# A change to a kernel

A Trainium2 kernel in raw Bass. Each change is traced through the code before it is run; then its result is given, and at the end why.

## The inputs

From the reference program:

~~~python
D_MODEL = 1024
BATCH = 1
SEQ = 256
DEPTH = 2
GRID_W = 64
CTX_LEN = 256
N_MIXERS = 4
Q_BLOCK = 128
ROPE_BASE = 10000.0
EPS = 1e-6
ADA_CHUNKS = 6
RET_HEADS = 4
RET_DK = D_MODEL // RET_HEADS
RET_DV = 2 * RET_DK
RET_CHUNK = 128
DIFF_HEADS = 8
DIFF_DH = D_MODEL // (2 * DIFF_HEADS)
DIFF_DV = 2 * DIFF_DH
NA_HEADS = 16
NA_DH = D_MODEL // NA_HEADS
NA_WIN_H = 8
NA_WIN_W = 16
MLA_HEADS = 16
MLA_Q_RANK = 256
MLA_KV_RANK = 128
MLA_NOPE = 64
MLA_ROPE = 32
MLA_V = 64
MLA_QK = MLA_NOPE + MLA_ROPE
FFN_HIDDEN = -(-8 * D_MODEL // (3 * 256)) * 256
N_MIXERS_2 = 2
D_FF = 4 * D_MODEL
CONV_WIDTH = 31
CONV_DIM = D_MODEL
MLSTM_INNER = 2 * D_MODEL
MLSTM_HEADS = 4
MLSTM_HEAD_DIM = MLSTM_INNER // MLSTM_HEADS
QKV_CONV_WIDTH = 5
CHUNK = 128
N_A = (DEPTH + 1) // 2
N_B = DEPTH // 2
ALPHA = (2 * DEPTH) ** 0.25
BETA = (8 * DEPTH) ** -0.25
LN_EPS = 1e-5
_drawn_inputs = setup_inputs
def setup_inputs(seed=0):
    out = dict(first_inputs(seed))
    for name, value in second_inputs(seed + 1).items():
        if name != "x":
            out[name + "_2"] = value
    return out
def setup_inputs(seed=0):
    import zlib
    import numpy as np
    out = dict(_drawn_inputs(seed))
    spreads = {}
    factors = {'ret_norm_g': 8.0,
     'diff_q_norm_g': 8.0,
     'diff_k_norm_g': 8.0,
     'diff_lambda': 8.0,
     'diff_subln_g': 24.052,
     'ada_b_2': 2.995,
     'conv_b_pw1_2': 8.0,
     'conv_b_dw_2': 8.0,
     'conv_ln_g_2': 35.719,
     'conv_ln_b_2': 41.824,
     'conv_b_pw2_2': 22.635,
     'ml_b_conv_2': 8.0,
     'ml_b_o_2': 26.115,
     'ml_gn_g_2': 28.546,
     'ml_skip_2': 28.586}
    for name, (base, spread) in spreads.items():
        noise = np.random.default_rng([zlib.crc32(name.encode()), seed]).standard_normal(out[name].shape)
        drawn = base * np.exp(spread * noise) if base else spread * noise
        out[name] = __import__('jax').numpy.asarray(drawn.astype(out[name].dtype))
    for name, factor in factors.items():
        out[name] = (out[name] * factor).astype(out[name].dtype)
    return out
~~~

## The kernel

This version passes the check below. Parts that the changes do not touch are left out, as marked.

~~~python
import math
from contextlib import ExitStack
import numpy as np
import concourse.bass as bass
from concourse import mybir
P = 128
D = 1024
LAT = 256
CTX = 256
TOK = LAT + CTX
DC = D // P
GRID_W = 64
# ... lines 13 to 28 left out
MLC = ML_INNER // P
# ... lines 30 to 42 left out
FIRST = {}
_n = 0
for _name, _count in PHASES:
    FIRST[_name] = _n
# ... lines 47 to 54 left out
UP = [("x", _t) for _t in range(5)]
# ... lines 56 to 66 left out
SLOTS = 4
LOOKAHEAD = SLOTS - 1
# ... lines 69 to 77 left out
              ("conv_ln_b", 8), ("b_pw2", 8), ("ln1_g", 16), ("ln1_b", 16), ("ln2_g", 16), ("ln2_b", 16),
              ("ml_b_conv", 16), ("ml_w_conv", 16 * ML_TAPS), ("gn_g", 16), ("skip", 16), ("b_gate", 1), ("gate_sel", 2 * 36),
              ("c_cols", 2 * DC), ("eps", 2)]
# ... lines 81 to 87 stand in the diff
          "lat_used": ("ada_pe_done", 1),
          "lat_std": ("ada_first0", 32),
          "lat_raw": ("ada_first1", 32),
# ... lines 91 to 148 left out
def program(nc, weights, ada, c_rows_d, x_t, ctx2_t, vecs_d, consts_d, ret_rope_d, ret_decay_d, diff_tab_d, lam_d,
# ... lines 150 to 154 left out
    AX = mybir.AxisListType
    MUL, ADD, SUB, MAX, MIN = ALU.mult, ALU.add, ALU.subtract, ALU.max, ALU.min
    ctx = ExitStack()
    with ctx:
        base = (nc.sbuf_base + 31) // 32 * 32
        def at(name, shape, offset, dt=F32):
            return nc.alloc_sbuf_tensor_at(name, shape, dt, offset=base + offset)
        K = 1024
        RAW = at("w_raw", [P, SLOTS, 1024], 0)
        WHI = at("w_hi", [P, SLOTS, 1024], 16 * K, F32R)
        WLO = at("w_lo", [P, SLOTS, 1024], 32 * K, F32R)
        X = at("x_res", [P, DC, TOK], 48 * K)
# ... lines 167 to 172 stand in the diff
        MOD = at("mod", [P, 4 * 2 * ADA_TILES], CONST_AT + 1024)
        VECS = at("vecs", [P, N_VEC], CONST_AT + 1024 + 1536)
        FUSE_AT = CONST_AT + 1024 + 1536 + 4 * ((N_VEC + 7) // 8 * 8)
# ... lines 176 to 184 left out
        AREA_B, AREA_E, AREA_F = (ada_area("b", H_AT), ada_area("e", ARENA + 44 * K), ada_area("f", ARENA + 64 * K))
# ... lines 186 to 193 left out
        DECAY_D = at("ret_decay", [P, 2, 2, 512], H_AT + 12 * K)
# ... lines 195 to 199 left out
        FHI = at("ffn_hi", [P, FFN_C, TOK], ARENA, F32R)
# ... lines 201 to 230 left out
                eng.wait_ge(S("tile_done"), FIRST[ph] + tile0 + DC // per)
# ... lines 232 to 245 left out
        def conv_rows(T, p, first, n=GRID_W):
            return T[:, p % CONV_RING, :].rearrange("p (r w) -> p r w", w=CONV_PITCH)[:, :, first:first + n]
        MHI = at("mlp_hi", [P, MLP_HALF_C, TOK], ARENA, F32R)
        MLO = at("mlp_lo", [P, MLP_HALF_C, TOK], ARENA + 32 * K, F32R)
# ... lines 250 to 267 left out
        MZ = at("ml_z", [P, MLC, LAT], ARENA + 64 * K)
# ... lines 269 to 285 left out
        XR = at("x_split", [P, DC, TOK], 48 * K, F32R)
        GSUM = at("ml_g_sum", [32, 2048], ARENA + 80 * K)
        GATE_ROWS = ((3, 4), (7, 2), (3, 4))
# ... lines 289 to 321 left out
        PS = [ctx.enter_context(nc.psum_tensor(f"bank{i}", [P, 512], F32)) for i in range(8)]
        sems = {}
        def S(name):
            held = SHARED[name][0] if name in SHARED else name
            if held not in sems:
                sems[held] = ctx.enter_context(nc.semaphore(held))
            return sems[held]
        def N(name, n):
            return (SHARED[name][1] if name in SHARED else 0) + n
# ... lines 331 to 341 left out
        def tmp(i, n=512):
            return TMP[:, 512 * i:512 * i + n]
# ... lines 344 to 367 left out
        def bank_ready(eng, ph, o, group=0):
# ... lines 369 to 372 left out
                eng.wait_ge(S("tile_done"), FIRST[ph] + COUNT[ph] // groups * (group + 1))
# ... lines 374 to 386 left out
        def _(sp):
# ... lines 388 to 395 left out
            sp.dma_start(RAW[:, LOOKAHEAD, :], weights[LOOKAHEAD]).then_inc(raw_full[LOOKAHEAD], 16)
# ... lines 397 to 400 left out
            def load_ada(g, slot, area):
                sp.dma_start(area[1][:, slot, :], ada[g + ADA_FIRST]).then_inc(ada_full[slot], 16)
# ... lines 403 to 413 left out
            def load_early_ada(ph, n_ada, g0, area, ahead=None):
                n0 = FIRST[ph] + SLOTS + LOOKAHEAD
                for t in range(COUNT[ph]):
                    if ahead is not None and t == COUNT[ph] - 2:
                        ahead()
                    slot = (n0 + t) % SLOTS
                    sp.wait_ge(S("w_lo_done"), t + (n0 + 1 - SLOTS))
                    sp.dma_start(RAW[:, slot, :], weights[t + n0]).then_inc(raw_full[slot], 16)
# ... lines 422 to 425 left out
            def load_phase(ph, n_ada=0, g0=0, area=None, goes_on=False, at_tile=0):
# ... lines 427 to 430 left out
                paired = n_ada if goes_on or not n_ada else n_ada - 4
                def step(t, s, with_ada):
                    slot = (n0 + s) % SLOTS
                    sp.wait_ge(S("w_lo_done"), t + (n0 + 1 - SLOTS))
                    sp.dma_start(RAW[:, slot, :], weights[t + n0]).then_inc(raw_full[slot], 16)
# ... lines 436 to 452 left out
            def next_rows():
                sp.wait_ge(S("ret_y_lo_done"), 16)
# ... lines 455 to 460 left out
            for slot in range(2):
                sp.wait_ge(S("raw_done"), DC + 4 + 2 * slot)
# ... lines 463 to 466 left out
            sp.wait_ge(S("tile_done"), FIRST["ffn0_out"])
# ... lines 468 to 492 left out
        def _(pool):
# ... lines 494 to 509 left out
            pool.wait_ge(S("tile_done"), FIRST["ffn0_out"] + COUNT["ffn0_out"])
# ... lines 511 to 529 left out
            pool.wait_ge(S("tile_done"), FIRST["ffn1_out"] + CTX2_AT + DC + 2)
            own(pool.memset(CIN[:, :, :], 0.0))
            def relu_lo(j, T):
                mlo, mhi = (MLO, MHI) if j == 0 else (MLO1, MHI1)
                for ph, _, done in MLP_PARTS[j]:
                    def tile(t, i, s, done=done):
                        pool.wait_ge(S("m_sq_done"), t + (done + 1))
                        pool.wait_ge(S("m_hi_done"), t + (done + 1))
# ... lines 538 to 543 left out
            pool.wait_ge(S("z_free"), MLC)
            pool.dma_start(z_spill, MZ[:, :, :]).then_inc(S("z_spilled"), 16)
# ... lines 546 to 564 left out
            pool.wait_ge(S("tile_done"), FIRST["ml_q"] + COUNT["ml_q"])
# ... lines 566 to 589 left out
        def _(pe):
            mm = nc.tensor.matmul
            def split_mm(out, lhs, rhs, start, stop):
                mm(out, lhs[0], rhs[0], start=start, stop=False)
                mm(out, lhs[0], rhs[1], start=False, stop=False)
# ... lines 595 to 600 stand in the diff
            def half_rows(g0, banks, m, j, between):
                for s in range(LOOKAHEAD):
                    pe.wait_ge(S("w_lo_done"), g0 + s + 1)
                for k in range(DC):
                    pe.wait_ge(S("lat_lo"), N("lat_lo", DC * j + k + 1))
                    for s in range(LOOKAHEAD):
                        split_mm(PS[banks[s]][:, L_COLS], w((g0 + s) % SLOTS, k * P, P),
                                 (HHI[:, k, L_COLS], HLO[:, k, L_COLS]), k == 0, k == DC - 1)
                    between(k)
                for k in range(DC):
                    pe.wait_ge(S("h_lo_done"), m * DC + k + 1)
                    for s in range(LOOKAHEAD):
                        last = split_mm(PS[banks[s]][:, C_COLS], w((g0 + s) % SLOTS, k * P, P),
                                        (HHI[:, k, C_COLS], HLO[:, k, C_COLS]), k == 0, k == DC - 1)
                        if k == DC - 1:
                            last.then_inc(S("tile_done"), 1)
            def half_cols(ph, hi, lo, ready, ready_base, bank_left, j, tail, steps, opening=0):
# ... lines 618 to 626 left out
                            last.then_inc(S("tile_done"), 1)
                ready_base = ready_base + opening
                for k in range(opening, n - tail):
                    slot = (g0 + k) % SLOTS
# ... lines 631 to 639 left out
                    last.then_inc(S("tile_done"), 1)
# ... lines 641 to 657 left out
                        last.then_inc(S("tile_done"), tail)
# ... lines 659 to 678 left out
            def ln_steps(i, j, xbase):
                if i == 1:
                    pe.wait_ge(S("lat_upd"), N("lat_upd", DC * (j + 1)))
                    for c in range(DC):
                        last = mm(PS[0][:, L_COLS], ONES[:, :], X[:, c, L_COLS], start=c == 0, stop=c == DC - 1)
                    last.then_inc(S("lat_sum"), 1)
                elif i >= 3:
                    lat_square_sum(i - 3, 1, j)
                if i == DC - 1:
                    for n in range(DC - 3, DC):
                        lat_square_sum(n, 1, j)
                    for c in range(DC):
                        pe.wait_ge(S("x_upd"), xbase + c + 1)
                        last = mm(PS[3][:, L_COLS], ONES[:, :], X[:, c, C_COLS], start=c == 0, stop=c == DC - 1)
                    last.then_inc(S("ln_sum_done"), 1)
            def ln_between(k, q):
                if 1 <= k < 5:
# ... lines 696 to 702 stand in the diff
                def tile(t, i, s):
                    slot, bank = (g0 + s) % SLOTS, s % 8
                    pe.wait_ge(S("w_lo_done"), t + (g0 + 1))
                    pe.wait_ge(S(free[s % kinds]), i * (body // kinds) + (granted + s // kinds + 1))
# ... lines 707 to 714 stand in the diff
                        pe.wait_ge(S("w_lo_done"), g0 + s + 1)
                    pe.wait_ge(S(free[s % kinds]), granted + s // kinds + 1)
                if upd0 is not None:
                    pe.wait_ge(S("x_upd"), upd0 + LOOKAHEAD)
                if half is not None:
                    half_rows(g0, range(LOOKAHEAD), m, *half)
# ... lines 721 to 728 stand in the diff
                    if at_first is not None:
                        at_first(s)
                    tile(s, 0, s)
                n = COUNT[ph] // body
                if n > 2:
                    with pe.Fori(1, n) as i:
                        for s in range(body):
                            tile(i * body + s, i, s)
                for t in range(n * body if n > 2 else body, COUNT[ph]):
                    tile(t, t // body, t % body)
            def gemm_cols(ph, T, hi, lo, ready, ready_base, bank_left=None):
                g0, n = FIRST[ph], COUNT[ph]
                for k in range(n):
                    slot = (g0 + k) % SLOTS
# ... lines 743 to 751 left out
                    last.then_inc(S("tile_done"), 1)
            def gemm_tokens(ph, group, n_k, hi, lo, n_t, bank0, first_wait, between):
                g0 = FIRST[ph] + group * n_k
                for k in range(n_k):
                    slot = (g0 + k) % SLOTS
# ... lines 757 to 766 left out
                    last.then_inc(S("tile_done"), 1)
# ... lines 768 to 811 left out
                        last.then_inc(S("tile_done"), 1)
# ... lines 813 to 889 left out
                        last.then_inc(S("tile_done"), 1)
# ... lines 891 to 976 left out
            def do_out(k, banks):
                slot = (FIRST["diff_out"] + k) % SLOTS
# ... lines 979 to 986 left out
                    last.then_inc(S("tile_done"), 1)
# ... lines 988 to 1005 left out
            for c in range(3, DC):
                square_sum(3, LAT, 0, c)
# ... lines 1008 to 1014 stand in the diff
            def pw1_bank(t):
                return 3 * (t // 2 % 2) + t % 2
            def conv_bank(p):
                return 3 * (p % 2) + 2
            def pw1_tile(t):
# ... lines 1020 to 1022 left out
                for k in range(DC):
                    last = split_mm(PS[pw1_bank(t)][:, :], w((FIRST["pw1"] + t) % SLOTS, k * P, P),
                                    (HHI[:, k, :], HLO[:, k, :]), k == 0, k == DC - 1)
                last.then_inc(S("tile_done"), 1)
            def conv_taps(p):
# ... lines 1028 to 1039 left out
                last.then_inc(S("conv_pe_done"), 1)
# ... lines 1041 to 1058 left out
                        last.then_inc(S("tile_done"), 1)
# ... lines 1060 to 1080 left out
            def tok_block(ph, hi, lo, half, s, t, stop):
                n_half = COUNT[ph] // 2
                slot = (FIRST[ph] + n_half * half + s) % SLOTS
# ... lines 1084 to 1089 left out
            def out_tokens(relu0, free0):
# ... lines 1091 to 1093 left out
                for half in range(2):
                    tail = 0 if half == 0 else LOOKAHEAD
                    for s in range(n_half - tail):
# ... lines 1097 to 1099 left out
                        for t in range(2):
                            if s == 0:
                                pe.wait_ge(S("m_relu_done"), relu0 + 2 * t + half + 1)
                            last = block(half, s, t)
                        last.then_inc(S("tile_done"), 1)
# ... lines 1105 to 1121 left out
            def mlp(j, T, q, m, xbase):
                if j:
                    turn_normed()
                    turn_over(3, 0)
                mhi, mlo = (MHI, MLO) if j == 0 else (MHI1, MLO1)
                for n, (ph_in, ph_out, done) in enumerate(MLP_PARTS[j]):
# ... lines 1128 to 1134 stand in the diff
                        out_tokens(done + COUNT[ph_in] - 8, before + 8)
                    elif n:
                        half_cols(ph_out, mhi, mlo, "mlp_free", before + 8, relu_left, 3, 2,
                                  lambda i: ln_steps(i, 3, xbase + 16))
                    else:
                        gemm_cols(ph_out, T, mhi, mlo, "mlp_free", before + 8, relu_left)
            mlp(0, TOK, 5, 5, 32 + 0)
            g0 = FIRST["up"]
            def up_bank(kind, t):
                return (t if kind == "x" else MLC + t) % 4
            def up_bank_left(kind, t):
                u = t - 4 if kind == "x" else MLC + t - 4
# ... lines 1147 to 1153 stand in the diff
            for n in range(LOOKAHEAD, COUNT["up"]):
                kind, t = UP[n]
                slot = (g0 + n) % SLOTS
                if (kind, t) == ("g", 0):
                    pe.wait_ge(S("wg_lo_done"), N("wg_lo_done", 1))
                pe.wait_ge(S("w_lo_done"), g0 + n + 1)
                if kind == "g":
                    jc, ih = t // 2, t % 2
                    for half in range(2):
                        bank = PS[4 + 2 * ih + half]
                        whi, wlo = w(slot, 512 * half, 512)
                        if jc < MLC - 1:
                            mm(bank[0:32, :], wg(jc, 32), whi, start=jc == 0, stop=False)
                            last = mm(bank[0:16, :], wg(jc, 16), wlo, start=False, stop=False)
                        else:
                            mm(bank[0:16, :], wg(jc, 16), wlo, start=False, stop=False)
                            last = mm(bank[0:32, :], wg(jc, 32), whi, start=False, stop=True)
                else:
# ... lines 1172 to 1179 stand in the diff
                for k in range(MLC):
                    tile = FIRST[ph] + 8 * g + k // 2
                    if k % 2 == 0:
                        pe.wait_ge(S("w_lo_done"), tile + 1)
                    ready(k)
                    for b in (0, 2, 3, 1) if k == 0 else range(4):
# ... lines 1186 to 1188 left out
                        if of_keys:
                            last = split_mm(PS[4 * (g % 2) + b][:, :], w(tile % SLOTS, k % 2 * 512 + b * P, P),
                                            (XMHI[:, k, :], XMLO[:, k, :]), k == 0, k == MLC - 1)
                        else:
                            last = split_mm(PS[4 * (g % 2) + b][:, :], (XMHI[:, k, part], XMLO[:, k, part]),
# ... lines 1194 to 1197 left out
                        last.then_inc(S("tile_done"), 1)
                    between(k)
            def gate_product(n, f, bank, hi, lo, first, last):
                a = LAT + 32 * (f % 8)
                both, high = (XR[:, GATE_ROWS[n][f // 8], a:a + m] for m in (32, 16))
# ... lines 1203 to 1232 left out
                                                   IDENT[0:32, 0:32])
                    last.then_inc(S("g_turned"), 1)
            def nothing(k):
# ... lines 1236 to 1242 stand in the diff
                    pe.wait_ge(S("gate_acc"), g - 1)
            for g in range(4):
                quarter("ml_v", g, nothing, lambda b, g=g: v_free(b, g),
                        (lambda k, g=g: turn_values(g - 1, k, 11)) if g else turn_sums)
            for g in range(4):
                def o_free(b, g=g):
                    if b == 1 and g < 2:
                        pe.wait_ge(S("gate_acc"), 3 + g)
                    elif b == 0 and g >= 2:
# ... lines 1252 to 1331 left out
                    last.then_inc(S("tile_done"), 1)
# ... lines 1333 to 1405 left out
                last.then_inc(S("tile_done"), 1)
# ... lines 1407 to 1417 left out
                last.then_inc(S("tile_done"), 1)
# ... lines 1419 to 1423 left out
                down_block(1, s, 1).then_inc(S("tile_done"), 1)
            mlp(1, LAT, 7, 7, 32 + 8 + 16)
        @block.scalar
        def _(act):
            def f(out, in_, func, **kw):
                return nc.scalar.activation(out, in_, func, **kw)
            own = Chain(act, S("act_own"))
            def hi(n, slot, first=False):
                act.wait_ge(raw_full[slot], raw_full_value(n, slot))
                if not first:
                    act.wait_ge(S("tile_done"), n - LOOKAHEAD)
                f(WHI[:, slot, :], RAW[:, slot, :], ACT.Copy).then_inc(S("w_hi_done"), 1)
# ... lines 1436 to 1453 left out
            def h_hi(m, T, shift):
# ... lines 1455 to 1477 left out
            def lat_h_hi(c, j, shift):
                act.wait_ge(S("lat_raw"), N("lat_raw", DC * j + c + 1))
                f(HHI[:, c, L_COLS], hbuf(c)[:, L_COLS], ACT.Identity, bias=shift(c, 0)).then_inc(S("lat_hi"), 1)
            def ctx_h_hi(m, shift, high=None):
                for c in range(DC):
                    act.wait_ge(S("raw_done"), m * DC + c + 1)
                    f(HHI[:, c, C_COLS], hbuf(c)[:, C_COLS], ACT.Identity, bias=shift(c, 1)).then_inc(S("h_hi_done"), 1)
# ... lines 1485 to 1538 left out
            f(vec("c_cols", 0, 2 * DC), vec("c_cols", 0, 2 * DC), ACT.Silu).then_inc(S("silu_c_done"), 1)
            f(C_ROWS[:, 0:2, :], C_ROWS[:, 0:2, :], ACT.Silu).then_inc(S("silu_c_done"), 1)
# ... lines 1541 to 1550 left out
            f(C_ROWS[:, 2:4, :], C_ROWS[:, 2:4, :], ACT.Silu).then_inc(S("silu_c_done"), 1)
            for t in range(16):
                hi_ahead("ret_qk", t, t)
                act.wait_ge(S("qk_lat"), t + 1)
                f(QK[:, t, LAT:TOK], PS[t % 8][:, LAT:TOK], ACT.Copy).then_inc(S("qk_free"), 1)
            def rv_copies(g):
                for t in (1, 3):
                    bank_ready(act, "ret_v", t, g)
                    f(RV[:, t, 512 * g:512 * (g + 1)], PS[4 * (g % 2) + t][:, :], ACT.Copy).then_inc(S("rv_act"), 1)
# ... lines 1560 to 1566 left out
            def ret_gate(t, i, s):
                hi_ahead("ret_g", t, s)
                act.wait_ge(S("tile_done"), t + (FIRST["ret_g"] + 1))
                f(RG[:, t, :], PS[s % 8][:, :], ACT.Silu).then_inc(S("rg_free"), 1)
# ... lines 1571 to 1573 left out
            act.wait_ge(S("tile_done"), 15 + (FIRST["ret_g"] + 1))
# ... lines 1575 to 1591 left out
            def ret_high(c):
                f(YHI[:, c, :], RG[:, c, :], ACT.Copy).then_inc(S("ret_y_hi_done"), 1)
# ... lines 1594 to 1596 left out
            f(RG[:, 15, :], PS[7][:, :], ACT.Silu).then_inc(S("rg_free"), 1)
# ... lines 1598 to 1629 left out
            def ffn(layer, T, q, m, x0):
                if layer == 0:
                    rms_halves(q, m, 0, x0, shifts(layer, 3))
                else:
                    squares(q, T, X, "x_upd", x0)
                    h_hi(m, T, shifts(layer, 3))
                ph = f"ffn{layer}_in"
                fhi = FHI if layer == 0 else FHI1
# ... lines 1638 to 1644 stand in the diff
                    else:
                        act.wait_ge(S(f"ffn{layer}_g_free"), p + 5)
                        f(fhi[:, p, 0:T], tmp(s // 2 % 2, T), ACT.Copy).then_inc(S("f_hi_done"), 1)
# ... lines 1648 to 1652 left out
                for t in range(FFN_C):
                    hi_ahead("ffn1_out", t, t)
                    c = t - CTX2_AT
                    if 0 <= c < DC:
                        act.wait_ge(S("c4_raw"), N("c4_raw", c + 1))
                        f(HHI[:, c, C_COLS], hbuf(c)[:, C_COLS], ACT.Identity, bias=shift(c, 1)).then_inc(S("c4_hi"), 1)
            ffn(0, TOK, 1, 1, 0)
# ... lines 1660 to 1670 left out
            def d_copies(g):
                for b in range(4):
                    act.wait_ge(S("dtok_turn"), 4 * g + b + 1)
                    dst = DQ[:, 2 * b:2 * b + 2, :].rearrange("p h n -> p (h n)") if g == 0 else DK[:, 4 * (g - 1) + b, :]
                    f(dst, PS[D_BANKS[g][b]][:, :], ACT.Copy).then_inc(S("dtok_copy"), 1)
            def v_copies(g):
                for i in (1, 3):
                    d_ready(act, g, i)
                    f(DV[:, i, 512 * (g - 3):512 * (g - 2)], PS[D_BANKS[g][i]][:, :], ACT.Copy).then_inc(S("v_free"), 1)
# ... lines 1680 to 1707 left out
            def d_pt_copy(a):
# ... lines 1709 to 1711 left out
                f(DPT[:, a % 2, :], PS[D_TURN[a % 2]][:, :], ACT.Copy).then_inc(S("d_pt"), 1)
# ... lines 1713 to 1749 left out
            f(WDHI[:, :], vec("w_dw", 0, 8 * CONV_W), ACT.Copy).then_inc(S("conv_w_hi_done"), 1)
            ffn(1, LAT, 3, 3, 16)
            h_hi(4, LAT, shifts(2, 0))
            def conv_diag(p):
                if p >= 2:
                    act.wait_ge(S("conv_pe_done"), p - 1)
# ... lines 1756 to 1761 left out
            for t in range(16):
# ... lines 1763 to 1767 left out
                    act.wait_ge(S("tile_done"), FIRST["pw1"] + t + 1)
# ... lines 1769 to 1772 left out
                else:
                    act.wait_ge(S("pw1_a_free"), p + 1)
                    if p >= CONV_RING:
                        act.wait_ge(S("conv_pe_done"), p - CONV_RING + 1)
                    f(CHI[:, p % CONV_RING, :], CIN[:, p % CONV_RING, :], ACT.Copy).then_inc(S("cin_hi_done"), 1)
# ... lines 1778 to 1802 left out
            f(CELL[:, 1:2], ONES[:, 0:1], ACT.Silu)
            for s, (c, cols) in enumerate(CZ_STEPS):
# ... lines 1805 to 1808 left out
                own(f(z, CZ[:, c, cols], ACT.Silu, scale=vec("conv_ln_g", c), bias=vec("conv_ln_b", c)))
                f(HHI[:, c, cols], z, ACT.Copy).then_inc(S("cz_hi_done"), 1)
            for t in range(1, COUNT["pw2"] - 1):
                hi_ahead("pw2", t, t)
            def mlp(j, T, q, m, ln):
                if j == 0:
                    ln_halves("pw2", q, m, 2, ln, fused_shift)
                mhi = MHI if j == 0 else MHI1
                for n, (ph, ph_out, done) in enumerate(MLP_PARTS[j]):
# ... lines 1818 to 1823 stand in the diff
                        act.wait_ge(S("m_relu_done"), t + (done + 1))
                        f(mhi[:, t, 0:T], tmp(3 + s % 2, T), ACT.Square).then_inc(S("m_hi_done"), 1)
                    tiles(act, COUNT[ph], 8, tile)
                    if j:
                        for t in range(COUNT[ph_out] - LOOKAHEAD):
# ... lines 1829 to 1839 left out
            for n in range(COUNT["up"]):
                kind, t = UP[n]
                hi_ahead("up", n, n)
                if n == 0:
                    act.wait_ge(S("ml_tables_in"), 16)
                    for a in range(2):
                        last = f(XR[:, 3 + a, LAT:TOK].rearrange("p (j g) -> p j g", g=32)[:, :, 0:16],
                                 X[:, 0, LAT + P * a:LAT + P * (a + 1)].rearrange("p (j g) -> p j g", g=16), ACT.Copy)
                    last.then_inc(S("wg_hi_done"), 1)
                if kind == "x":
# ... lines 1850 to 1857 stand in the diff
            def gate_hi(n):
                for a in range(2):
                    last = f(gate_split(n, a)[:, :, 0:16], gate_whole(n, a), ACT.Copy)
                last.then_inc(S("gw_hi"), 1)
            def x_conv(k):
# ... lines 1863 to 1867 left out
                f(XC[:, k, 0:LAT], M_ACC[:, 0:LAT], ACT.Silu, bias=vec("ml_b_conv", k))
                f(XC[:, k, LAT:TOK], M_ACC[:, ML_CTX:ML_CTX + CTX], ACT.Silu, bias=vec("ml_b_conv", k))\
                    .then_inc(S("xc_done"), 1)
            def ml_v_copies(g):
                for t in (1, 3):
                    bank_ready(act, "ml_v", t, g)
                    f(MV[:, t, 512 * g:512 * (g + 1)], PS[4 * (g % 2) + t][:, :], ACT.Copy).then_inc(S("v_done"), 1)
            def vt_hi(c):
# ... lines 1876 to 1878 left out
                f(VHI[:, :], PS[c // 4 % 2 * 4][:, :], ACT.Copy).then_inc(S("vt_done"), 1)
            act.wait_ge(S("tile_done"), FIRST["ml_v"])
# ... lines 1881 to 1898 left out
            def x_hi(k):
                act.wait_ge(S("tile_done"), FIRST["ml_o"] + 48 + k + 1)
                f(XMHI[:, k, :], XC[:, k, :], ACT.Copy).then_inc(S("xc_hi_done"), 1)
# ... lines 1902 to 1919 left out
            def k_copies(g):
# ... lines 1921 to 1927 left out
                for o in range(4):
                    bank_ready(act, "ml_k", o, g)
                    if o % 2:
                        f(MK[:, 4 * g + o, :], PS[4 * (g % 2) + o][:, :], ACT.Copy).then_inc(S("k_done"), 1)
                    f(KHI[:, o, :], PS[4 * (g % 2) + o][:, :], ACT.Copy).then_inc(S("k_hi"), 1)
# ... lines 1933 to 1937 left out
            def rb_copies(n0, n1):
                for n in range(n0, n1):
                    act.wait_ge(S("rb_mm"), n + 1)
                    f(X[:, n, LAT:TOK], PS[1 + n % 2][:, 0:LAT], ACT.Copy).then_inc(S("rb_copy"), 1)
# ... lines 1942 to 1992 left out
            def copy_gate_row(n):
                act.wait_ge(S("g_rows"), N("g_rows", n + 1))
                f(gate_row(n // 2, n % 2), halves(PS[(0, 2, 1, 3)[n]][:, :]), ACT.Copy).then_inc(S("g_copied"), 1)
            def y_hi(c):
                act.wait_ge(S("ml_y_raw"), c + 1)
                f(MYHI[:, c, :], tmp(c % 4, LAT), ACT.Copy).then_inc(S("ml_y_hi"), 1)
# ... lines 1999 to 2040 left out
            for g in range(4):
                act.wait_ge(S("f1_raw"), N("f1_raw", g + 1))
                f(HHI[:, 2 * g:2 * g + 2, P:LAT], FRAW[1][:, 2 * g:2 * g + 2, :], ACT.Copy).then_inc(S("f1_hi"), 1)
            mlp(1, LAT, 7, 7, 3)
        @block.vector
        def _(dve):
            V = nc.vector
            own = Chain(dve, S("dve_own"))
            def lo(n, slot):
                dve.wait_ge(S("w_hi_done"), n + 1)
                V.tensor_tensor(WLO[:, slot, :], RAW[:, slot, :], WHI[:, slot, :].bitcast(F32), SUB)\
                    .then_inc(S("w_lo_done"), 1)
# ... lines 2053 to 2058 stand in the diff
                    ins = V.scalar_tensor_tensor(junk[:, :] if st == 0 else tile, tile, 1.0, rows[:, st, :], MUL, MUL,
                                                 accum_out=MOD[:, bass.ds(a * 2 + st, 1)])
                return ins
# ... lines 2062 to 2075 left out
            def weights_only(ph, n_ada=0, g0=0, area=None, less=0):
                def both(t, i, s):
# ... lines 2078 to 2135 left out
                        dve.wait_ge(S("tile_done"), FIRST[ph] + COUNT[ph] - tail)
# ... lines 2137 to 2144 left out
            def lat_residual(c, layer, gate, j):
                dve.wait_ge(S("lat_bank"), N("lat_bank", DC * j + c // 2 * 2 + 2))
                half_residual(c, 0, layer, gate).then_inc(S("lat_upd"), 1)
            def ctx_residual(ph, c, layer, gate, j):
# ... lines 2149 to 2151 left out
                    dve.wait_ge(S("tile_done"), FIRST[ph] + COUNT[ph])
                half_residual(c, 1, layer, gate).then_inc(S("x_upd"), 1)
# ... lines 2154 to 2164 left out
            def lat_lo(c, j, shift):
                dve.wait_ge(S("lat_hi"), N("lat_hi", DC * j + c + 1))
                V.scalar_tensor_tensor(HLO[:, c, L_COLS], hbuf(c)[:, L_COLS], shift(c, 0),
                                       HHI[:, c, L_COLS].bitcast(F32), ADD, SUB).then_inc(S("lat_lo"), 1)
            def ctx_modulate(m, scale, shift, low=None):
                for c in range(DC + 1):
# ... lines 2171 to 2176 left out
                    if g >= 0:
                        dve.wait_ge(S("h_hi_done"), m * DC + g + 1)
                        V.scalar_tensor_tensor(HLO[:, g, C_COLS], hbuf(g)[:, C_COLS], shift(g, 1),
                                               HHI[:, g, C_COLS].bitcast(F32), ADD, SUB).then_inc(S("h_lo_done"), 1)
# ... lines 2181 to 2244 left out
            def log_sigmoid(q, x, a, e, u, l, t1, out, weights=None):
                V.scalar_tensor_tensor(a, x, -1.0, x, MUL, MAX).then_inc(S("ls_abs"), 1)
# ... lines 2247 to 2285 left out
            dve.wait_ge(S("w_lo_done"), LOOKAHEAD)
# ... lines 2287 to 2291 left out
                dve.wait_ge(S("tile_done"), FIRST["ret_qk"] + t + 1)
# ... lines 2293 to 2320 left out
            def ret_decay(h):
                same, cross = DECAY_D[:, h % 2, 0, :], DECAY_D[:, h % 2, 1, :]
# ... lines 2323 to 2326 left out
                V.tensor_tensor(cross, RET_EXP[:, 2, :], RET_EXP[:, 3, :], ADD).then_inc(S("decay_used"), 1)
# ... lines 2328 to 2356 left out
            def ret_lo(c):
                dve.wait_ge(S("ret_y_hi_done"), c + 1)
                V.tensor_tensor(YLO[:, c, :], RG[:, c, :], YHI[:, c, :].bitcast(F32), SUB)\
                    .then_inc(S("ret_y_lo_done"), 1)
# ... lines 2361 to 2400 left out
            def ffn(layer, T, q, m, x0):
# ... lines 2402 to 2404 left out
                    inverse_std(q, T)
                    modulate(m, T, *mods(layer, 3))
# ... lines 2407 to 2422 stand in the diff
                        dve.wait_ge(S("f_lo_done"), p + (FFN_C * layer + 1))
                if layer == 0:
# ... lines 2425 to 2432 left out
                else:
# ... lines 2434 to 2453 left out
                    def lat_low(c):
                        dve.wait_ge(S("h_hi_done"), 4 * DC + c + 1)
                        V.scalar_tensor_tensor(HLO[:, c, L_COLS], hbuf(c)[:, L_COLS], shift(c, 0),
                                               HHI[:, c, L_COLS].bitcast(F32), ADD, SUB).then_inc(S("h_lo_done"), 1)
# ... lines 2458 to 2479 left out
            def d_sum(g, i):
                dve.wait_ge(S("dtok_sq"), 4 * g + i + 1)
                V.reduce_sum(d_root(g, i), by_map(DSQ[:, i % 2, :]), AX.X).then_inc(S("dtok_sum"), 1)
# ... lines 2483 to 2527 left out
            V.reduce_sum(DCOL[:, 3:4], DLAM[:, 128:192], AX.X).then_inc(S("lam_dot"), 1)
# ... lines 2529 to 2533 left out
            def d_maxima(u):
                if u >= 2:
                    dve.wait_ge(S("d_exp"), 2 * (u - 1))
                for m in range(2):
                    col = 4 + 2 * (u % 2) + m
                    dve.wait_ge(S("d_score"), 2 * u + m + 1)
                    V.tensor_reduce(DCOL[:, col:col + 1], PS[D_SCORE[u % 2][m]][:, :], AX.X, MIN).then_inc(S("d_max"), 1)
# ... lines 2541 to 2614 left out
            def conv_input(p):
                ps, gate = PS[3 * (p % 2) + 1], tmp(3 + p % 2)
# ... lines 2617 to 2634 left out
            for p in range(DC):
                t = 2 * p + 1
                dve.wait_ge(S("tile_done"), FIRST["pw1"] + t + 1)
# ... lines 2638 to 2659 left out
                dve.wait_ge(S("conv_pe_done"), p + 1)
# ... lines 2661 to 2756 left out
            def down_features():
                gain, bias = FUSE[:, 0:2 * DC], FUSE[:, 2 * DC:4 * DC]
                def raw(t, c):
# ... lines 2760 to 2766 left out
                for b in range(2):
# ... lines 2768 to 2774 left out
                    for g in (2 * b, 2 * b + 1):
                        raw(1, 2 * g)
                        raw(1, 2 * g + 1).then_inc(S("f1_raw"), 1)
                    for g in (2 * b, 2 * b + 1):
                        low(g)
            def norm_modulate(ln, q, m, T, half):
# ... lines 2781 to 2785 left out
                ph, n, gate = half
                ln_halves(ph, q, m, n, ln, 2, gate, gain_of, bias_of)
            def keep_x(c, T):
                own(V.tensor_tensor(X[:, c, 0:T], X[:, c, 0:T], tmp(2, T), MUL))
                a_gain, a_bias = FUSE[:, 4 * DC:5 * DC], FUSE[:, 5 * DC:6 * DC]
                own(V.tensor_scalar(X[:, c, 0:T], X[:, c, 0:T], a_gain[:, c:c + 1], a_bias[:, c:c + 1], MUL, ADD))
            def weights_and_keep(ph, T, n_ada, g0, area, first_banks):
                for t in range(COUNT[ph]):
# ... lines 2794 to 2798 left out
                    if 4 <= t < 4 + DC:
                        keep_x(t - 4, T)
            def mlp(j, T, q, m, ln, x0):
                layer = 2 + j
                if j:
                    down_features()
                    lo_ahead("down", 15, 15)
                else:
                    norm_modulate(ln, q, m, T, ("pw2", 2, 2))
                for n, (ph, ph_out, done) in enumerate(MLP_PARTS[j]):
                    before = done + 8 * (2 * j + n)
                    def tile(t, i, s):
                        lo_ahead(ph, t, s)
# ... lines 2812 to 2820 stand in the diff
                    if j == 0 and n == 0:
                        dve.wait_ge(S("ada_used"), 136)
                        ada_finish(136, 144)
                        weights_and_keep(ph_out, T, 16, 136, AREA_F,
                                         lambda: residual(ph_out, T, layer, 5, x0, range(LOOKAHEAD)))
                    elif j == 0:
                        def both(t, i, s):
                            lo_ahead(ph_out, t, s)
                            ada_tile(t, i, s, SLOTS, 168, AREA_F)
                        tiles(dve, 8, SLOTS, both)
# ... lines 2831 to 2833 left out
                        for t in range(8, COUNT[ph_out] - 2):
                            lo_ahead(ph_out, t, t)
# ... lines 2836 to 2842 left out
                                dve.wait_ge(S("tile_done"), FIRST[ph_out] + MLP_HALF_C)
# ... lines 2844 to 2854 left out
            for n in range(COUNT["up"]):
                kind, t = UP[n]
                lo_ahead("up", n, n)
                if n == 0:
                    dve.wait_ge(S("wg_hi_done"), N("wg_hi_done", 1))
                    for a in range(2):
                        both = XR[:, 3 + a, LAT:TOK].rearrange("p (j g) -> p j g", g=32)
                        last = V.tensor_tensor(both[:, :, 16:32], X[:, 0, LAT + P * a:LAT + P * (a + 1)]
                                               .rearrange("p (j g) -> p j g", g=16), both[:, :, 0:16].bitcast(F32), SUB)
                    last.then_inc(S("wg_lo_done"), 1)
                if kind == "x":
# ... lines 2866 to 2873 stand in the diff
            def gate_lo(n):
                dve.wait_ge(S("gw_hi"), N("gw_hi", n + 1))
# ... lines 2876 to 3154 left out
                    dve.wait_ge(S("tile_done"), FIRST["down"] + MLC // 2)
# ... lines 3156 to 3163 left out
            dve.wait_ge(S("tile_done"), FIRST["down"] + COUNT["down"])
# ... lines 3165 to 3211 left out
def kernel(**inputs):
# ... lines 3213 to 3216 left out
    def ffn(layer):
# ... lines 3218 to 3226 left out
    up = a["ml_w_up_2"][0]
# ... lines 3228 to 3300 left out
~~~

## The check

Each version is built for the chip and then run in the instruction-level simulator with its race detector on. The run must end, and the outputs must be finite and agree with the reference within bounds. A version can fail by a data race, a semaphore race, a deadlock, NaN or inf, wrong values, a read of memory that it has not written, or a refusal by the build. The simulator fills memory that was never written with NaN and refuses most reads of bytes that still belong to an earlier tile. The race detector takes semaphore waits and drains, with what follows from them, as order. Queue order serves between TensorE's matmuls and transposes, except in the row-tile case below; on another engine it does not order a compute instruction's write after an earlier compute instruction's read, whatever the distance. It also counts as data races, when nothing orders them, two engines on one PSUM bank and 32-partition quadrant, reads included; two matmuls from different row tiles of one tiling mode into one bank and quadrant; and two Pool instructions in which different Q7 cores both read or both write the same 16 partitions, the cores being counted from each operand's start partition. A wait on an engine's compute instruction covers its earlier compute instructions. Most reads of SBUF or PSUM bytes last written under another tensor's name are refused, padding included.

## Change 1, to the kernel above

~~~diff
--- before.py
+++ after.py
@@ -81,7 +81,10 @@
 SHARED = {"conv_w_hi_done": ("decay_exp", RET_HEADS),
           "d_turned": ("ret_o_done", 16),
           "d_ssq": ("ret_y_done", 16),
+          "z_summed": ("conv_pe_done", 8),
           "d_std": ("silu_c_done", 3),
+          "f1_silu": ("ret_y_hi_done", 16),
+          "f1_product": ("ret_y_lo_done", 16),
           "lat_bank": ("qk_free", 24),
           "lat_upd": ("qk_rope_done", 16),
           "lat_sq": ("rg_free", 24),
@@ -167,6 +170,7 @@
         H_AT, ARENA, TMP_AT, CONST_AT = 64 * K, 96 * K, 192 * K, 202 * K
         HHI = at("h_hi", [P, DC, TOK], H_AT, F32R)
         HLO = at("h_lo", [P, DC, TOK], H_AT + 16 * K, F32R)
+        HBOTH = at("h_both", [P, 2, DC, TOK], H_AT, F32R)
         TMP = at("tmp", [P, 2560], TMP_AT)
         IDENT = at("ident", [P, P], CONST_AT)
         ONES = at("ones", [P, P], CONST_AT + 512)
@@ -595,6 +599,17 @@
                 return mm(out, lhs[1], rhs[0], start=False, stop=stop)
             def w(slot, a, n):
                 return WHI[:, slot, a:a + n], WLO[:, slot, a:a + n]
+            def paired_mm(bank, lhs, both, start, stop):
+                sums, cross = bank[:, :].rearrange("p (a n) -> p a n", a=2), bank[:, LAT:2 * LAT]
+                if stop:
+                    mm(cross, lhs[1], both[:, 0, :], start=False, stop=False)
+                    return mm(sums, lhs[0], both, start=False, stop=True)
+                mm(sums, lhs[0], both, start=start, stop=False)
+                return mm(cross, lhs[1], both[:, 0, :], start=False, stop=False)
+            def feature_mm(bank, slot, k, T, paired):
+                if paired:
+                    return paired_mm(bank, w(slot, k * P, P), HBOTH[:, :, k, 0:LAT], k == 0, k == DC - 1)
+                return split_mm(bank[:, 0:T], w(slot, k * P, P), (HHI[:, k, 0:T], HLO[:, k, 0:T]), k == 0, k == DC - 1)
             def turn_over(n, bank):
                 for _ in range(n):
                     mm(PS[bank][:, 0:256], ONES[:, :], VECS[:, 0:256], start=True, stop=True)
@@ -696,7 +711,7 @@
                     for i in (2 * k - 2, 2 * k - 1):
                         ctx_square_sum(q, i)
             def gemm_rows(ph, T, m, free, body=8, granted=0, upd0=None, half=None, ahead=LOOKAHEAD,
-                          at_first=None):
+                          at_first=None, paired=False):
                 g0, kinds = FIRST[ph], len(free)
                 for name in free:
                     pe.sem_inc(S(name), 8 // kinds)
@@ -707,8 +722,7 @@
                     if upd0 is not None and isinstance(t, int) and t < 8:
                         pe.wait_ge(S("x_upd"), upd0 + t + 1)
                     for k in range(DC):
-                        last = split_mm(PS[bank][:, 0:T], w(slot, k * P, P), (HHI[:, k, 0:T], HLO[:, k, 0:T]),
-                                        k == 0, k == DC - 1)
+                        last = feature_mm(PS[bank], slot, k, T, paired)
                     last.then_inc(S("tile_done"), 1)
                 for s in range(ahead):
                     if half is None:
@@ -721,8 +735,7 @@
                 for k in range(DC if half is None else 0):
                     pe.wait_ge(S("h_lo_done"), m * DC + k + 1)
                     for s in range(ahead):
-                        last = split_mm(PS[s][:, 0:T], w((g0 + s) % SLOTS, k * P, P),
-                                        (HHI[:, k, 0:T], HLO[:, k, 0:T]), k == 0, k == DC - 1)
+                        last = feature_mm(PS[s], (g0 + s) % SLOTS, k, T, paired)
                         if k == DC - 1:
                             last.then_inc(S("tile_done"), 1)
                 for s in range(ahead, body):
@@ -1008,7 +1021,7 @@
             turn_over(7, 1)
             pe.wait_ge(S("std_done"), 4)
             ffn1_free = ["ffn1_a_free", "ffn1_g_free"]
-            gemm_rows("ffn1_in", LAT, 3, ffn1_free)
+            gemm_rows("ffn1_in", LAT, 3, ffn1_free, paired=True)
             for name in ffn1_free:
                 pe.wait_ge(S(name), 4 + 22)
             gemm_cols("ffn1_out", LAT, FHI1, FLO1, "f_lo_done", FFN_C)
@@ -1128,7 +1141,7 @@
                     before = done + 8 * (2 * j + n)
                     gemm_rows(ph_in, T, m, ["mlp_free"], granted=before, upd0=xbase + 8 if n else None,
                               half=None if j or n else (2, lambda k: ln_between(k, q)),
-                              ahead=2 if j else LOOKAHEAD)
+                              ahead=2 if j else LOOKAHEAD, paired=bool(j))
                     def relu_left(o, n=done + COUNT[ph_in] - 8):
                         pe.wait_ge(S("m_relu_done"), n + o + 1)
                     if j:
@@ -1147,7 +1160,7 @@
                 if 0 <= u < MLC:
                     pe.wait_ge(S("up_free"), u + 1)
                 elif u >= MLC:
-                    pe.wait_ge(S("z_free"), u - MLC + 1)
+                    pe.wait_ge(S("z_summed"), N("z_summed", u - MLC + 1))
             def wg(jc, n):
                 return XR[:, 3 + jc // 8, LAT + 32 * (jc % 8):LAT + 32 * (jc % 8) + n]
             half_rows(g0, range(LOOKAHEAD), 6, 3, lambda k: ln_between(k, 6))
@@ -1172,8 +1185,7 @@
                     T = TOK if kind == "x" else LAT
                     up_bank_left(kind, t)
                     for k in range(DC):
-                        last = split_mm(PS[up_bank(kind, t)][:, 0:T], w(slot, k * P, P),
-                                        (HHI[:, k, 0:T], HLO[:, k, 0:T]), k == 0, k == DC - 1)
+                        last = feature_mm(PS[up_bank(kind, t)], slot, k, T, kind == "z")
                 last.then_inc(S("tile_done"), 1)
             def quarter(ph, g, ready, free, between):
                 of_keys = ph == "ml_k"
@@ -1236,7 +1248,7 @@
                 pass
             def v_free(b, g):
                 if g == 0:
-                    pe.wait_ge(S("z_free"), MLC - 4 + b + 1)
+                    pe.wait_ge(S("z_summed"), N("z_summed", MLC - 4 + b + 1))
                 elif g == 1 and b == 0:
                     pe.wait_ge(S("g_added"), N("g_added", 1))
                 elif g > 1 and b == 1:
@@ -1638,7 +1650,15 @@
                 def tile(t, i, s):
                     hi_ahead(ph, t, s)
                     p = i * 4 + s // 2
-                    if s % 2 == 0:
+                    if layer == 1:
+                        gate, both = tmp(3 + s // 2 % 2, T), tmp(s // 2 % 2, T)
+                        if s % 2 == 0:
+                            act.wait_ge(S("ffn1_a_free"), p + 5)
+                            f(gate, gate, ACT.Silu).then_inc(S("f1_silu"), 1)
+                        else:
+                            act.wait_ge(S("f1_product"), p + N("f1_product", 1))
+                            f(fhi[:, p, 0:T], both, ACT.Copy).then_inc(S("f_hi_done"), 1)
+                    elif s % 2 == 0:
                         act.wait_ge(S("tile_done"), t + (FIRST[ph] + 1))
                         act.wait_ge(S(f"ffn{layer}_g_free"), p + 3)
                         f(tmp(3 + s // 2 % 2, T), PS[s][:, 0:T], ACT.Silu).then_inc(S(f"ffn{layer}_a_free"), 1)
@@ -1818,6 +1838,10 @@
                     before = done + 8 * (2 * j + n)
                     def tile(t, i, s):
                         hi_ahead(ph, t, s)
+                        if j:
+                            act.wait_ge(S("m_sq_done"), t + (done + 1))
+                            f(mhi[:, t, 0:T], tmp(s % 2, T), ACT.Copy).then_inc(S("m_hi_done"), 1)
+                            return
                         act.wait_ge(S("tile_done"), t + (FIRST[ph] + 1))
                         act.wait_ge(S("mlp_free"), t + (before + 7))
                         f(tmp(3 + s % 2, T), PS[s][:, 0:T], ACT.Relu).then_inc(S("m_relu_done"), 1)
@@ -1850,8 +1874,8 @@
                     act.wait_ge(S("tile_done"), FIRST["up"] + n + 1)
                     f(XMHI[:, t, :], PS[t % 4][:, :], ACT.Copy).then_inc(S("up_hi_done"), 1)
                 elif kind == "z":
-                    act.wait_ge(S("tile_done"), FIRST["up"] + n + 1)
-                    f(MZ[:, t, :], PS[t % 4][:, 0:LAT], ACT.Silu).then_inc(S("z_free"), 1)
+                    act.wait_ge(S("z_summed"), N("z_summed", t + 1))
+                    f(MZ[:, t, :], MZ[:, t, :], ACT.Silu).then_inc(S("z_free"), 1)
             for b in range(2):
                 f(GSUM[0:32, 1024 + 512 * b:1536 + 512 * b], PS[6 + b][0:32, :], ACT.Copy)\
                     .then_inc(S("g_copied_act"), 1)
@@ -2053,6 +2077,8 @@
             def lo_ahead(ph, t, s):
                 n0 = FIRST[ph] + LOOKAHEAD
                 lo(t + n0, (n0 + s) % SLOTS)
+            def halves_sum(out, bank):
+                return V.tensor_reduce(out, bank[:, :].rearrange("p (a n) -> p n a", a=2), axis=AX.X, op=ADD)
             def ada_product(a, tile, area):
                 junk, _, rows = area
                 for st in range(2):
@@ -2407,16 +2433,27 @@
                 ph = f"ffn{layer}_in"
                 fhi, flo = (FHI, FLO) if layer == 0 else (FHI1, FLO1)
                 def tile(t, i, s, t0=0):
-                    lo_ahead(ph, t + t0, s + t0)
+                    if layer == 0 or s % 2 == 0:
+                        lo_ahead(ph, t + t0, s + t0)
                     if layer == 0:
                         ada_tile(t, i, s, 8, 48 + t0, AREA_G)
+                    p = i * 4 + (s // 2 + t0 // 2)
+                    if layer == 1 and s % 2 == 0:
+                        dve.wait_ge(S("tile_done"), t + (FIRST[ph] + 1))
+                        halves_sum(tmp(3 + s // 2 % 2, T), PS[s]).then_inc(S("ffn1_a_free"), 1)
                     if s % 2:
-                        p = i * 4 + (s // 2 + t0 // 2)
                         raw = tmp(s // 2 % 2, T)
                         dve.wait_ge(S("tile_done"), t + (FIRST[ph] + t0 + 1))
-                        dve.wait_ge(S(f"ffn{layer}_a_free"), p + 5)
-                        V.tensor_tensor(raw, PS[s % 8][:, 0:T], tmp(3 + s // 2 % 2, T), MUL)\
-                            .then_inc(S(f"ffn{layer}_g_free"), 1)
+                        if layer == 0:
+                            dve.wait_ge(S("ffn0_a_free"), p + 5)
+                            V.tensor_tensor(raw, PS[s % 8][:, 0:T], tmp(3 + s // 2 % 2, T), MUL)\
+                                .then_inc(S("ffn0_g_free"), 1)
+                        else:
+                            halves_sum(raw, PS[s]).then_inc(S("ffn1_g_free"), 1)
+                            dve.wait_ge(S("ffn1_g_free"), p + 5)
+                            dve.wait_ge(S("f1_silu"), p + N("f1_silu", 1))
+                            V.tensor_tensor(raw, raw, tmp(3 + s // 2 % 2, T), MUL).then_inc(S("f1_product"), 1)
+                            lo_ahead(ph, t, s)
                         dve.wait_ge(S("f_hi_done"), p + (FFN_C * layer + 1))
                         V.tensor_tensor(flo[:, p, 0:T], raw, fhi[:, p, 0:T].bitcast(F32), SUB)\
                             .then_inc(S("f_lo_done"), 1)
@@ -2812,9 +2849,15 @@
                         if j == 0:
                             ada_tile(t, i, s, 8, 120 + 32 * n, AREA_F)
                         raw, r = tmp(s % 2, T), tmp(3 + s % 2, T)
+                        if j:
+                            dve.wait_ge(S("tile_done"), t + (FIRST[ph] + 1))
+                            halves_sum(r, PS[s]).then_inc(S("m_relu_done"), 1)
                         dve.wait_ge(S("m_relu_done"), t + (done + 1))
                         dve.wait_ge(S("mlp_free"), t + (before + 7))
-                        V.tensor_tensor(raw, r, r, MUL).then_inc(S("m_sq_done"), 1)
+                        if j:
+                            V.scalar_tensor_tensor(raw, r, 0.0, r, MAX, MUL).then_inc(S("m_sq_done"), 1)
+                        else:
+                            V.tensor_tensor(raw, r, r, MUL).then_inc(S("m_sq_done"), 1)
                     if j == 0 and n == 0:
                         rows_back(6)
                     tiles(dve, COUNT[ph], 8, tile)
@@ -2866,8 +2909,11 @@
                     dve.wait_ge(S("up_hi_done"), t + 1)
                     V.tensor_tensor(XMLO[:, t, :], PS[t % 4][:, :], XMHI[:, t, :].bitcast(F32), SUB)\
                         .then_inc(S("up_free"), 1)
-                elif kind == "z" and t >= DC:
-                    keep_x(t - DC, LAT)
+                elif kind == "z":
+                    dve.wait_ge(S("tile_done"), FIRST["up"] + n + 1)
+                    halves_sum(MZ[:, t, :], PS[t % 4]).then_inc(S("z_summed"), 1)
+                    if t >= DC:
+                        keep_x(t - DC, LAT)
             dve.wait_ge(S("tile_done"), FIRST["up"] + COUNT["up"])
             for b in range(2):
                 V.tensor_copy(GSUM[0:32, 512 * b:512 * (b + 1)], PS[4 + b][0:32, :]).then_inc(S("g_copied_dve"), 1)
~~~

### Trace

1. The hunks, in order.
   - SHARED gains z_summed (conv_pe_done + 8), f1_silu (ret_y_hi_done + 16) and f1_product (ret_y_lo_done + 16).
   - A new SBUF name HBOTH `[P, 2, DC, TOK]` F32R at H_AT is laid over HHI and HLO.
   - New `paired_mm` and `feature_mm` put two 256-column halves in one bank.
   - `gemm_rows` gets `paired`. It is on for ffn1_in, for the second MLP's input and, through `feature_mm`, for the z tiles of `up`.
   - PE waits on z banks move from z_free to z_summed (`up_bank_left`, `v_free`).
   - ACT in ffn1 runs Silu in place on tmp(3/4) and copies the product. In mlp(1) it copies tmp(0/1). For z it runs Silu on MZ in place.
   - DVE gets `halves_sum`, used in ffn1, mlp(1) and z. In mlp(1) it also gets a max-mult in place of the square.

2. Arithmetic of `paired_mm`. `sums` is the bank as `[P, 2, 256]`, and `cross` is columns 256..511.
   - At k=0 the first matmul has start=True over all 512 columns: half 0 gets WHI·HHI and half 1 gets WHI·HLO. Then WLO·HHI is added to half 1.
   - At k=3 both accumulate.
   - At k=7 the cross product goes first and `sums` ends with stop=True.
   - The sum of halves is the three products of `split_mm`. The 512 fp32 columns fill one 2 KiB bank, and the Trainium skill (PSUM) allows up to that per matmul.
   - Only one group is open per bank, so the start flag clears nobody else's bits.

3. Operand shapes. `HBOTH[:, :, k, 0:LAT]` is `[128, 2, 256]` with a step of 8·512 = 4096 elements. HHI takes 8·512·4 = 16 KiB, so a=1 begins exactly at H_AT + 16 K, where HLO begins. The address geometry is right. `halves_sum` views a bank as `[P, 256, 2]` and reduces the last axis into `[P, 256]`. It takes one PSUM input on VectorE, which is legal.

4. ffn1 counts. PE grants 4 to each free semaphore.
   - p=0: DVE lifts ffn1_a_free to 5, and ACT waits for 0+5, then Silu raises f1_silu to 17. DVE sums the gate bank, ffn1_g_free reaches 5, and it waits for 5 and for f1_silu 17. The product takes f1_product to 17, which ACT waits for.
   - p=10: a_free 15, f1_silu 27, f1_product 27.
   - p=21: 26, which is the 4+22 PE waits for before gemm_cols.
   
   Counts agree.

5. Could ffn1 stall, since the odd-tile `lo_ahead(ph, t, s)` now follows the product? At odd t, DVE needs tile t itself, whose low weights were made at t-3. ACT issues `hi_ahead` before waiting for f1_product, and that wait is met by a product that precedes DVE's `lo_ahead`. ACT's Silu needs only the sum of tile t-1. No cycle.

6. Reuse of tmp in ffn1. Does the sum into tmp(3 + p%2) overwrite a gate still being read? The last readers are ACT Silu p-2 and DVE product p-2. DVE waited f_hi_done for p-2, which ACT raises after f1_product for p-2. Raw tmp(p%2) is read by the low subtraction, and `dve.wait_ge(S("f_lo_done"), p + (FFN_C * layer + 1))` closes it.

7. mlp(1) reuse. At t the sum writes tmp(3 + t%2), last read by the max-mult of t-2. The mlp_free wait at t-1 reaches only tiles 0..t-3, so is t-2 unordered? DVE first runs `lo_ahead(t)`, which waits for ACT's high part of tile t. ACT issued that after waiting m_sq_done for tile t-1, so t-2 has finished. It closes. For raw, mlp_free at `t + (before + 7)` covers Pool's tile t-2, whose printed waits include m_hi_done, hence ACT's Copy. max(r,0)·r is the squared relu.

8. m_relu_done is now raised by DVE instead of ACT when j=1. DVE waited for all of mlp(0)'s values before, so ACT's increments precede DVE's. The wait after `halves_sum` on the same engine serves as the read-after-write order.

9. Shared semaphores.
   - conv_pe_done ends at 8 (one per p), and DVE waits for 8 before it can raise z_summed to 9.
   - ret_y_lo_done ends at 16, as the SP wait for 16 shows. Both uses are raised by DVE, and both uses of ret_y_hi_done are raised by ACT.
   - ACT and PE use N(), so z tile 0 waits for 9 and tile 15 for 24.

10. z. DVE writes `MZ[:, t, :]` under its own name, ACT rewrites it after z_summed, and z_free still precedes the spill. Earlier DVE reads of that arena, the ada area, precede low splits that PE waited for before the tile, so tile_done orders them.

11. The remaining question: who writes HBOTH before PE reads it? The printed writes of those bytes are ACT's `f(HHI[:, c, L_COLS], ...)` and `f(HHI[:, 2 * g:2 * g + 2, P:LAT], ...)`, and DVE's `V.scalar_tensor_tensor(HLO[:, c, L_COLS], ...)`. All go under h_hi or h_lo. The diff adds no write to HBOTH, and its only use is the moving operand in `feature_mm`. The high parts elsewhere are reread as `HHI[...].bitcast(F32)`, which keeps the name. The check refuses most reads of bytes last written under another tensor's name. HBOTH is a separate `at("h_both", ...)` allocation, not a view of h_hi.

12. The first such read is ffn1_in: `gemm_rows("ffn1_in", LAT, 3, ffn1_free, paired=True)`, k=0, s=0. It waits h_lo_done ≥ 25, so order is fine, but the bytes at H_AT were last written under h_hi and those at H_AT + 16 K under h_lo. The same occurs in mlp(1) and z, on every schedule.

13. Weighing: arithmetic, counts, reuse and bank order all close. The one fault is certain, and is met at the first paired matmul of ffn1_in: a read through h_both of bytes that belong to h_hi and h_lo. The forecast is a refused read. What doubt remains is whether that ownership check treats a full overlay as the check text words it.

Verdict before the run: it reads memory that it has not written, or goes out of bounds (chance of passing: 19 in 100).

### Result

The version read memory that it had not written, or went out of bounds.

~~~text
RuntimeError: Attempt to read data for sbuf tensor h_both_55 (id: 12) accessed memory that's potentially conflicting with
  - h_hi_53 (line 164, 
~~~

## Trying a fix

Steps 11 and 12 found this fault. The message, cut after "line 164,", names `h_both_55` (id 12) as the reader and `h_hi_53` as the conflicting tensor. The repair must give both writers and the paired reader one allocation; slicing `HBOTH` keeps the 512-column matmul.

~~~diff
--- before.py
+++ after.py
@@ -169,7 +169,6 @@
         X = at("x_res", [P, DC, TOK], 48 * K)
         H_AT, ARENA, TMP_AT, CONST_AT = 64 * K, 96 * K, 192 * K, 202 * K
-        HHI = at("h_hi", [P, DC, TOK], H_AT, F32R)
-        HLO = at("h_lo", [P, DC, TOK], H_AT + 16 * K, F32R)
         HBOTH = at("h_both", [P, 2, DC, TOK], H_AT, F32R)
+        HHI, HLO = HBOTH[:, 0, :, :], HBOTH[:, 1, :, :]
         TMP = at("tmp", [P, 2560], TMP_AT)
         IDENT = at("ident", [P, P], CONST_AT)
~~~

Every write through `HHI` or `HLO` now lands under `h_both`, at the same addresses, so the paired reads in ffn1_in, the second MLP and z find their own bytes. No space or count changes. The printed uses only slice, and `both[:, 0, :]` already slices a view that way. A left-out use that needs a tensor rather than a view, or a later fault hidden by this one, remains possible. A pass is likely. Chance of passing: 82 in 100.

The patched version passed the check.

The run confirms that views of one allocation satisfy the check; it says nothing of a chip, where the patched version was not run. The addresses and instructions stay as they were, so the patch quiets the check rather than changing what the program does. It gives up no overlap and no part of the change. The forecast's "The printed uses only slice" is false: `HHI[:, c, L_COLS].bitcast(F32)` also reinterprets the view.

## Why change 1 failed

The deciding rule is the check's: most reads of bytes last written under another tensor's name are refused, even where address and order are right. Before the change, PE read these bytes through `HHI` and `HLO`, the names under which ACT and DVE had written them.

On a chip the operand is a start address with steps and counts, as the Trainium skill's SBUF page says. `a=1` starts 4096 elements on, inside the 8192-element row of `h_both`, exactly at `HLO`'s bytes, and PE waits on `h_lo_done`. By the code only the checker objects; not run on a chip.

The trace in hindsight. The forecast was right. Step 11 decided it, and step 12 placed the first read, which the message does not contradict.

The ada area of step 10 is likely `AREA_F`, printed as `ada_area("f", ARENA + 64 * K)`, where `MZ` also begins; what else used those bytes is partly in left-out lines, so that closure covers only the printed users. Step 9's "conv_pe_done ends at 8 (one per p)" leans on DVE's printed loop, `conv_taps` being only partly printed. Its "ret_y_lo_done ends at 16, as the SP wait for 16 shows" leans on a wait for at least 16, which does not show that no later increment follows.

The recounted numbers hold: 4096-element step, 16 KiB per half, 5 and 17 at p=0, 26 at p=21, 9 and 24 for z. Steps 7 and 11 are inexact without changing the outcome. Step 7 says `lo_ahead(t)` waits for the high part of tile t; it is that of weight tile t + 3, which ACT splits in its own step t, so the ordering stands. Step 11's list of printed writes is incomplete: it leaves out the `C_COLS` writes and `f(HHI[:, c, cols], z, ACT.Copy)`, also under `h_hi` or `h_lo`, and DVE's earlier writes to `DECAY_D`, which overlaps part of these bytes under `ret_decay`. The calls before ffn1_in are `h_hi(m, T, shifts(layer, 3))` on ACT and `modulate(m, T, *mods(layer, 3))` on DVE, whose bodies are left out, so step 12's last writers could not be read from the printed lines; the message bears out `h_hi` and is cut before it could name another tensor.

The first result settles step 13's doubt: here the read through a full overlay, of bytes last written under another tensor's name, is refused. The pass of the patched version shows that the counts, reuse and bank order of the change met no objection from the check once the name was shared.

To carry over. When a change lays a new `alloc_sbuf_tensor_at` name over bytes that other names write, check under which name each read's bytes were last written; matching addresses and waits do not satisfy this checker, whereas views of one allocation share its name.
